# A change to a kernel

A Trainium2 kernel in Tile. Each change is traced through the code before it is run; then its result is given, and at the end why.

## The inputs

From the reference program:

~~~python
D_MODEL = 1024
BATCH = 1
SEQ = 512
DEPTH = 1
CHUNK = 64
EPS = 1e-6
MLA_HEADS = 8
MLA_Q_RANK = 384
MLA_KV_RANK = 256
MLA_NOPE = 64
MLA_ROPE = 32
MLA_V = 64
MLA_QK = MLA_NOPE + MLA_ROPE
ROPE_THETA = 10000.0
Q_BLOCK = 128
RWKV_HEADS = 8
RWKV_HEAD = 64
RWKV_DIM = RWKV_HEADS * RWKV_HEAD
W_LORA = 64
A_LORA = 64
G_LORA = 128
LN_X_EPS = 64e-5
MIX_WIDTH = MLA_HEADS * MLA_V + RWKV_DIM
MLA_COLS = MLA_Q_RANK + MLA_KV_RANK + MLA_ROPE
RWKV_COLS = 3 * RWKV_DIM + W_LORA + A_LORA + G_LORA
IN_COLS = MLA_COLS + RWKV_COLS
MLA_SPLITS = (MLA_Q_RANK, MLA_Q_RANK + MLA_KV_RANK)
RWKV_SPLITS = (RWKV_DIM, 2 * RWKV_DIM, 3 * RWKV_DIM, 3 * RWKV_DIM + W_LORA, 3 * RWKV_DIM + W_LORA + A_LORA)
PEER_HEADS = 8
N_KEYS = 128
N_EXPERTS = N_KEYS * N_KEYS
PEER_DQ = 256
PEER_DHALF = PEER_DQ // 2
PEER_TOPK = 16
TOK_BLOCK = 128
kernel_name = "hybrid_mla_rwkv7_peer_block"
~~~

The reference program's inputs, by name, type and shape:

~~~text
x: float32 [1, 512, 1024]
positions: int32 [1, 512]
g_mix: float32 [1, 1024]
w_in: float32 [1, 1024, 2464]
rwkv_mu: float32 [1, 1792]
g_cq: float32 [1, 384]
g_ckv: float32 [1, 256]
w_uq: float32 [1, 384, 768]
w_uk: float32 [1, 256, 512]
w_uv: float32 [1, 256, 512]
g_qnorm: float32 [1, 96]
g_knorm: float32 [1, 96]
g_attn_out: float32 [1, 512]
w0: float32 [1, 512]
w2: float32 [1, 64, 512]
a0: float32 [1, 512]
a2: float32 [1, 64, 512]
g2: float32 [1, 128, 512]
k_k: float32 [1, 512]
k_a: float32 [1, 512]
r_k: float32 [1, 8, 64]
ln_x_w: float32 [1, 512]
ln_x_b: float32 [1, 512]
w_o: float32 [1, 1024, 1024]
g_ffn: float32 [1, 1024]
w_pq: float32 [1, 1024, 2048]
sub_keys: float32 [1, 8, 2, 128, 128]
expert_u: float32 [1, 16384, 1024]
expert_v: float32 [1, 16384, 1024]
~~~

## The kernel

This version passes the check below.

~~~python
import math
from contextlib import ExitStack
import concourse.bass as bass
import concourse.tile as tile
from concourse import mybir
from concourse._compat import with_exitstack
F32 = mybir.dt.float32
BF16 = mybir.dt.bfloat16
I32 = mybir.dt.int32
U32 = mybir.dt.uint32
AF = mybir.ActivationFunctionType
OP = mybir.AluOpType
AX = mybir.AxisListType
PSUM = bass.MemoryType.PSUM
P = 128
D = 1024
S = 512
NB = S // P
NB_RUN = NB
KC = D // P
C = 64
EPS = 1e-6
QR, KVR, ROPE, NOPE, QK = 384, 256, 32, 64, 96
H = 8
RW = 512
LNX_EPS = 64e-5
TOPK = 16
NEG = -3.0e38
MASKED = -1.0e30
LD = -0.5 * math.exp(-0.5)
TWO_PI = (6.28125, 0.0019350051879882812, 3.0199157663e-07)
CV = {}
_n = 0
for _name, _w in (("g_mix", 8), ("mu", 14), ("w0", 4), ("a0", 4), ("k_k", 4), ("k_a", 4), ("r_k", 4),
                  ("g_cq", 3), ("g_ckv", 2), ("ln_w", 4), ("ln_b", 4), ("g_ao", 4), ("g_ffn", 8)):
    CV[_name] = (_n, _n + _w)
    _n += _w
NCV = _n
RV = {}
_n = 0
for _name, _w in (("g_ffn", D), ("g_qn", QK), ("g_kn", QK)):
    RV[_name] = (_n, _n + _w)
    _n += _w
NRV = _n
RUNS = [(a, TOPK // (a + 1)) for a in range(TOPK)]
NCAND = sum(n for _, n in RUNS)
T4, T2, WS, GA = 14, 24, 4, 4
GROUP = 32
GATHERED = (0, 1)
DENSE = (2, 3)
HALF = 64
SUB = 16
TAP = None
MARK = None
def mark(nc, label):
    if MARK is not None:
        MARK.append((label, nc.get_next_instruction_name()))
def tap(nc, name, ap):
    if TAP is not None and name in TAP:
        nc.sync.dma_start(TAP[name], ap)
@with_exitstack
def layer_kernel(ctx: ExitStack, tc: tile.TileContext, x, pos, cvec, rvec, w_mla, w_rwkv, w_uq, w_ukv, lora_g2,
                 w_o, w_pq, keys, expert_ut, expert_u, expert_v, out):
    nc = tc.nc
    con = ctx.enter_context(tc.tile_pool(name="con", bufs=1))
    gp = ctx.enter_context(tc.tile_pool(name="gp", bufs=1))
    dp = ctx.enter_context(tc.tile_pool(name="dp", bufs=1, space=bass.MemoryType.DRAM))
    psp = ctx.enter_context(tc.tile_pool(name="psp", bufs=8, space=PSUM))
    early = ctx.enter_context(ExitStack())
    pre = early.enter_context(tc.tile_pool(name="pre", bufs=1))
    wk = early.enter_context(tc.tile_pool(name="wk", bufs=1))
    mm, act, V, G = nc.tensor.matmul, nc.scalar.activation, nc.vector, nc.gpsimd
    cnt = [0]
    def bank(parts=P):
        cnt[0] += 1
        return psp.tile([P, 512], F32, tag="ps", name=f"ps{cnt[0]}")
    def sb(shape, tag, bufs=1, dt=F32):
        cnt[0] += 1
        return wk.tile(shape, dt, tag=tag, name=f"{tag}{cnt[0]}", bufs=bufs)
    def big(*shape, parts=P, dt=F32):
        n = math.prod(shape)
        t = sb([P, D], "t4", T4)[:parts, :n]
        names = "abcd"[:len(shape)]
        if len(shape) == 1:
            return t
        return t.rearrange(f"p ({' '.join(names)}) -> p {' '.join(names)}", **dict(zip(names[1:], shape[1:])))
    def med(*shape, parts=P):
        n = math.prod(shape)
        t = sb([P, 512], "t2", T2)[:parts, :n]
        names = "abcd"[:len(shape)]
        if len(shape) == 1:
            return t
        return t.rearrange(f"p ({' '.join(names)}) -> p {' '.join(names)}", **dict(zip(names[1:], shape[1:])))
    def cst(shape, name, dt=F32, pool=pre):
        return pool.tile(shape, dt, name=name)
    def gb(shape, tag, bufs=1, dt=F32):
        cnt[0] += 1
        return gp.tile(shape, dt, tag=tag, name=f"{tag}{cnt[0]}", bufs=bufs)
    def load_x(b):
        t = big(D)
        nc.sync.dma_start(t, x[b * P:(b + 1) * P, :])
        return t
    x0 = load_x(0)
    cv = cst([P, NCV], "cv")
    nc.sync.dma_start(cv, cvec)
    def col(name, i=None):
        a, b = CV[name]
        return cv[:, a:b] if i is None else cv[:, a + i:a + i + 1]
    rv = cst([P, NRV], "rv")
    def row(name):
        a, b = RV[name]
        return rv[:, a:b]
    def late_loads():
        nc.sync.dma_start(rv, rvec.to_broadcast([P, NRV]))
    jp = cst([P, P], "jp", I32)
    G.iota(jp, pattern=[[1, P]], base=0, channel_multiplier=-1)
    ident = cst([P, P], "ident", pool=con)
    V.tensor_scalar(ident, jp, 0.0, None, op0=OP.is_equal)
    colj = med(C).bitcast(I32)
    G.iota(colj, pattern=[[1, C]], base=0, channel_multiplier=0)
    rowi = med(C).bitcast(I32)
    G.iota(rowi, pattern=[[0, C]], base=0, channel_multiplier=1)
    V.tensor_scalar(rowi, rowi, C - 1, None, op0=OP.bitwise_and)
    xor_i = med(C).bitcast(I32)
    V.tensor_tensor(xor_i, rowi, colj, op=OP.bitwise_xor)
    xor_f = med(C)
    V.tensor_copy(xor_f, xor_i)
    dlt = med(C)
    V.tensor_tensor(dlt, rowi, colj, op=OP.subtract)
    eye = cst([P, C], "eye")
    V.tensor_scalar(eye, dlt, 0.0, None, op0=OP.is_equal)
    low = cst([P, C], "low")
    V.tensor_scalar(low, dlt, 0.0, None, op0=OP.is_gt)
    upp = cst([P, C], "upp")
    V.tensor_scalar(upp, dlt, 0.0, None, op0=OP.is_lt)
    bdm = cst([P, 2, C], "bdm")
    V.memset(bdm, 0.0)
    V.memset(bdm[0:C, 0, :], 1.0)
    V.memset(bdm[C:P, 1, :], 1.0)
    bones = bdm.rearrange("p a b -> p (a b)")
    LEVELS = [1, 2, 4, 8, 16, 32]
    lmask, lmask_bd = {}, {}
    lev1t = med(C)
    for b in LEVELS:
        m = cst([P, C], f"lm{b}", BF16)
        V.tensor_scalar(m, xor_f, float(b), None, op0=OP.is_ge)
        V.scalar_tensor_tensor(m, xor_f, float(2 * b), m, op0=OP.is_lt, op1=OP.mult)
        if b == 1:
            V.tensor_tensor(lev1t, m, upp, op=OP.mult)
        V.tensor_tensor(m, m, low, op=OP.mult)
        V.tensor_tensor(m, m, eye, op=OP.add)
        lmask[b] = m
        if b > 1:
            mb = cst([P, 2, C], f"lmb{b}", BF16)
            V.tensor_tensor(mb, m[:, None, :].to_broadcast([P, 2, C]), bdm, op=OP.mult)
            lmask_bd[b] = mb
    mmask = cst([P, 2, C], "mmask")
    V.tensor_copy(mmask[:, 0, :], upp)
    V.tensor_tensor(mmask[:, 1, :], upp, eye, op=OP.add)
    predl = cst([P, 2, C], "predl", I32)
    V.tensor_tensor(predl, upp[:, None, :].to_broadcast([P, 2, C]), bdm, op=OP.mult)
    pred1 = cst([P, C], "pred1", I32)
    V.tensor_copy(pred1, lev1t)
    eyebd = cst([P, 2, C], "eyebd")
    V.tensor_tensor(eyebd, eye[:, None, :].to_broadcast([P, 2, C]), bdm, op=OP.mult)
    INT = cst([P, H, 2, C], "INT")
    Y1 = cst([P, H, C], "Y1")
    YB = cst([P, H, 2, C], "YB")
    G.memset(YB, 0.0)
    V.tensor_copy(INT, eyebd[:, None].to_broadcast([P, H, 2, C]))
    V.tensor_copy(Y1, eye[:, None].to_broadcast([P, H, C]))
    reset = cst([P, 8, C], "reset", BF16)
    V.memset(reset, 1.0)
    V.memset(reset[:, :, 0:1], 0.0)
    ST = [cst([P, 4, P], f"ST{i}") for i in range(2)]
    for s in ST:
        V.memset(s, 0.0)
    WB = [cst([P, 4, 2, C + 1], f"WB{i}") for i in range(2)]
    for s in WB:
        V.memset(s[:, :, :, 0:1], 1.0)
    mhalf = cst([P, 16], "mhalf")
    V.memset(mhalf, -0.5)
    w0h = cst([P, 4], "w0h")
    V.tensor_scalar(w0h, col("w0"), 0.5, None, op0=OP.mult)
    a0h = cst([P, 4], "a0h")
    V.tensor_scalar(a0h, col("a0"), 0.5, None, op0=OP.mult)
    nka = cst([P, 4], "nka")
    V.tensor_scalar(nka, col("k_a"), -1.0, None, op0=OP.mult)
    omka = cst([P, 4], "omka")
    V.tensor_scalar(omka, col("k_a"), -1.0, 1.0, op0=OP.mult, op1=OP.add)
    ommu = cst([P, 14], "ommu")
    V.tensor_scalar(ommu, col("mu"), -1.0, 1.0, op0=OP.mult, op1=OP.add)
    qmask = cst([1, P], "qmask")
    V.memset(qmask, 0.0)
    V.memset(qmask[:, 0:C], 1.0)
    kmask = cst([1, C], "kmask")
    V.memset(kmask, MASKED)
    iotap = cst([P, P], "iotap", pool=con)
    G.iota(iotap, pattern=[[1, P]], base=0, channel_multiplier=0, allow_small_or_imprecise_dtypes=True)
    nd = len(DENSE) * P
    i1T = cst([P, nd], "i1T", pool=con)
    i2T = cst([P, nd], "i2T", pool=con)
    gT = cst([P, nd], "gT", pool=con)
    x2d = dp.tile([NB, P, D], F32, name="x2d")
    h2r = dp.tile([NB, P, D], F32, name="h2r")
    h2d = dp.tile([P, KC, nd], F32, name="h2d")
    iotac = cst([P, NCAND], "iotac")
    G.iota(iotac, pattern=[[1, NCAND]], base=0, channel_multiplier=0, allow_small_or_imprecise_dtypes=True)
    posi = cst([P, NB], "posi", I32)
    nc.sync.dma_start(posi, pos)
    cs = cst([P, NB, 2, 16], "cs")
    invf = cst([P, 16], "invf")
    for j in range(16):
        V.memset(invf[:, j:j + 1], float(10000.0 ** (-j / 16.0)))
    posf = cst([P, NB], "posf")
    V.tensor_copy(posf, posi)
    ang = cst([P, NB, 16], "ang")
    V.tensor_tensor(ang, posf[:, :, None].to_broadcast([P, NB, 16]), invf[:, None, :].to_broadcast([P, NB, 16]),
                    op=OP.mult)
    kr = cst([P, NB, 16], "kr")
    red = cst([P, NB, 16], "red")
    for i, ph in ((0, 0.25), (1, 0.0)):
        V.tensor_scalar(kr, ang, 1.0 / (2 * math.pi), ph, op0=OP.mult, op1=OP.add)
        V.tensor_scalar(kr, kr, 12582912.0, None, op0=OP.add)
        V.tensor_scalar(kr, kr, -12582912.0, None, op0=OP.add)
        src = ang
        for c in TWO_PI:
            V.scalar_tensor_tensor(red, kr, -c, src, op0=OP.mult, op1=OP.add)
            src = red
        if ph:
            V.tensor_scalar(red, red, math.pi / 2, None, op0=OP.add)
        V.tensor_scalar(red, red, 3.1415925, -3.1415925, op0=OP.min, op1=OP.max)
        act(cs[:, :, i, :], red, AF.Sin)
    kd = [dp.tile([QK, H, P], F32, name=f"kd{b}") for b in range(NB - 1)]
    vd = [dp.tile([P, RW], F32, name=f"vd{b}") for b in range(NB - 1)]
    def wtile(src):
        w = sb([P, D], "wst", WS)[:, :math.prod(src.shape[1:])]
        if len(src.shape) == 3:
            w = w.rearrange("p (a b) -> p a b", a=src.shape[1])
        nc.sync.dma_start(w, src)
        return w
    def bc(ap, n):
        return ap[:, :, None].to_broadcast([ap.shape[0], ap.shape[1], n])
    def bm(ap, n):
        return ap[:, None, :].to_broadcast([ap.shape[0], n, ap.shape[1]])
    def rstd(ss, n, scale, eps, tag):
        v = sb([P, n], tag + "v")
        V.tensor_scalar(v, ss, scale, eps, op0=OP.mult, op1=OP.add)
        r = sb([P, n], tag + "r")
        G.tensor_tensor(r, v, mhalf[:, :n], op=OP.pow)
        return r
    def square_sum(src, n, acc):
        scr = big(D)
        act(scr[:, :n], src, AF.Square, accum_out=acc)
    def head_squares(src, n, acc, h0=0):
        for i in range(src.shape[1]):
            act(sb([P, QK], "hscr", 2)[:, :n], src[:, i, :], AF.Square, accum_out=acc[:, h0 + i:h0 + i + 1])
    def norm_in(xt, hT, carry):
        ss = sb([P, 1], "ss")
        square_sum(xt, D, ss)
        r = rstd(ss, 1, 1.0 / D, EPS, "nx")
        act(xt, xt, AF.Copy, scale=r)
        if carry is None:
            V.memset(hT[:, :, 0:1], 0.0)
        else:
            V.tensor_copy(hT[:, :, 0:1], carry)
        for i in range(2):
            p = bank()
            for j in range(4):
                nc.tensor.transpose(p[:, j * P:(j + 1) * P], xt[:, (4 * i + j) * P:(4 * i + j + 1) * P], ident)
            V.tensor_tensor(hT[:, 4 * i:4 * i + 4, 1:P + 1], p.rearrange("p (a b) -> p a b", a=4),
                            bc(col("g_mix")[:, 4 * i:4 * i + 4], P), op=OP.mult)
            yield
        carry = sb([P, KC, 1], "carry", 2)
        V.tensor_copy(carry, hT[:, :, P:P + 1])
        return carry
    def rwkv_in(hT):
        pm = {}
        for g, cols in (("x", (12, 13)), ("k", range(4, 8)), ("r", range(4)), ("v", range(8, 12))):
            pm[g] = med(len(cols), P)
            for i, c in enumerate(cols):
                w = wtile(w_rwkv[c])
                p = bank()
                for kc in range(KC):
                    mm(p[:, :P + 1], w[:, kc, :], hT[:, kc, :], start=kc == 0, stop=kc == KC - 1)
                t = pm[g][:, i, :]
                act(t, p[:, 1:P + 1], AF.Copy, scale=ommu[:, c:c + 1])
                V.scalar_tensor_tensor(t, p[:, 0:P], col("mu", c), t, op0=OP.mult, op1=OP.add)
                yield
        return pm
    def mla(b, hT, yT):
        pq, pk = bank(), bank()
        for kc in range(KC):
            w = wtile(w_mla[kc * P:(kc + 1) * P, :])
            mm(pq[:, :QR], hT[:, kc, 1:P + 1], w[:, 0:QR], start=kc == 0, stop=kc == KC - 1)
            mm(pk[:, :KVR + ROPE], hT[:, kc, 1:P + 1], w[:, QR:], start=kc == 0, stop=kc == KC - 1)
            if kc % 2:
                yield
        ss = sb([P, 2], "mss")
        square_sum(pq[:, :QR], QR, ss[:, 0:1])
        square_sum(pk[:, :KVR], KVR, ss[:, 1:2])
        V.tensor_scalar(ss[:, 0:1], ss[:, 0:1], KVR / QR, None, op0=OP.mult)
        r = rstd(ss, 2, 1.0 / KVR, EPS, "ml")
        cq = med(QR)
        act(cq, pq[:, :QR], AF.Copy, scale=r[:, 0:1])
        ckv = med(KVR)
        act(ckv, pk[:, :KVR], AF.Copy, scale=r[:, 1:2])
        kro = sb([P, ROPE], "kro")
        V.tensor_copy(kro, pk[:, KVR:KVR + ROPE])
        yield
        cqT = med(3, P)
        p = bank()
        for j in range(3):
            nc.tensor.transpose(p[:, j * P:(j + 1) * P], cq[:, j * P:(j + 1) * P], ident)
        V.tensor_tensor(cqT, p[:, :QR].rearrange("p (a b) -> p a b", a=3), bc(col("g_cq"), P), op=OP.mult)
        ckT = med(2, P)
        p = bank()
        for j in range(2):
            nc.tensor.transpose(p[:, j * P:(j + 1) * P], ckv[:, j * P:(j + 1) * P], ident)
        V.tensor_tensor(ckT, p[:, :KVR].rearrange("p (a b) -> p a b", a=2), bc(col("g_ckv"), P), op=OP.mult)
        yield
        q = big(H, QK)
        qs = sb([P, H], "qs")
        qps = [bank(), bank()]
        for kc in range(3):
            w = wtile(w_uq[kc * P:(kc + 1) * P, :])
            for i in range(2):
                mm(qps[i][:, :4 * QK], cqT[:, kc, :], w[:, i * 4 * QK:(i + 1) * 4 * QK], start=kc == 0,
                   stop=kc == 2)
            yield
        for i in range(2):
            head_squares(qps[i][:, :4 * QK].rearrange("p (a b) -> p a b", a=4), QK, qs, 4 * i)
        yield
        qr = rstd(qs, H, 1.0 / QK, EPS, "qn")
        for i in range(2):
            V.tensor_tensor(q[:, 4 * i:4 * i + 4, :], qps[i][:, :4 * QK].rearrange("p (a b) -> p a b", a=4),
                            bc(qr[:, 4 * i:4 * i + 4], QK), op=OP.mult)
        yield
        V.tensor_tensor(q, q, bm(row("g_qn"), H), op=OP.mult)
        cos, sin = cs[:, b, 0, :], cs[:, b, 1, :]
        def rope(dst, src, n):
            t1, t2 = src[:, :, 0:16], src[:, :, 16:32]
            c_, s_ = bm(cos, n), bm(sin, n)
            u = med(4, n, 16)
            V.tensor_tensor(u[:, 0], t1, c_, op=OP.mult)
            V.tensor_tensor(u[:, 1], t2, s_, op=OP.mult)
            V.tensor_tensor(u[:, 2], t1, s_, op=OP.mult)
            V.tensor_tensor(u[:, 3], t2, c_, op=OP.mult)
            V.tensor_tensor(dst[:, :, 0:16], u[:, 0], u[:, 1], op=OP.subtract)
            V.tensor_tensor(dst[:, :, 16:32], u[:, 2], u[:, 3], op=OP.add)
        rope(q[:, :, NOPE:], q[:, :, NOPE:], H)
        yield
        kps, vps = bank(), bank()
        for kc in range(2):
            w = wtile(w_ukv[kc * P:(kc + 1) * P, :])
            mm(kps, ckT[:, kc, :], w[:, 0:RW], start=kc == 0, stop=kc == 1)
            mm(vps, ckT[:, kc, :], w[:, RW:], start=kc == 0, stop=kc == 1)
            yield
        vb = med(RW)
        act(vb, vps, AF.Copy)
        k = big(H, QK)
        k3 = kps.rearrange("p (a b) -> p a b", a=H)
        ks = sb([P, H], "ks")
        head_squares(k3, NOPE, ks)
        k2 = sb([P, 1], "k2")
        square_sum(kro, ROPE, k2)
        yield
        V.tensor_scalar(ks, ks, k2, None, op0=OP.add)
        kr_ = rstd(ks, H, 1.0 / QK, EPS, "kn")
        V.tensor_tensor(k[:, :, 0:NOPE], k3, bc(kr_, NOPE), op=OP.mult)
        V.tensor_tensor(k[:, :, 0:NOPE], k[:, :, 0:NOPE], bm(row("g_kn")[:, 0:NOPE], H), op=OP.mult)
        yield
        krg = sb([P, 1, ROPE], "krg")
        V.tensor_tensor(krg[:, 0, :], kro, row("g_kn")[:, NOPE:], op=OP.mult)
        rope(krg, krg, 1)
        V.tensor_tensor(k[:, :, NOPE:], bm(krg[:, 0, :], H), bc(kr_, ROPE), op=OP.mult)
        qT = big(H, P, parts=QK)
        kb = big(H, P, parts=QK)
        for i in range(2):
            p = bank()
            for j in range(4):
                nc.tensor.transpose(p[:QK, j * P:(j + 1) * P], q[:, 4 * i + j, :], ident)
            act(qT[:, 4 * i:4 * i + 4, :], p[:QK].rearrange("p (a b) -> p a b", a=4), AF.Copy, scale=QK ** -0.5)
            yield
            p = bank()
            for j in range(4):
                nc.tensor.transpose(p[:QK, j * P:(j + 1) * P], k[:, 4 * i + j, :], ident)
            act(kb[:, 4 * i:4 * i + 4, :], p[:QK].rearrange("p (a b) -> p a b", a=4), AF.Copy)
            yield
        if b + 1 < NB:
            nc.sync.dma_start(kd[b], kb)
            nc.sync.dma_start(vd[b], vb)
        kTs, vs = [], []
        for j in range(b):
            kTs.append(big(H, P, parts=QK))
            nc.sync.dma_start(kTs[j], kd[j])
            vs.append(med(RW))
            nc.sync.dma_start(vs[j], vd[j])
        kTs.append(kb)
        vs.append(vb)
        nk = (b + 1) * P
        mx = sb([P, H], "mx")
        z = sb([P, H], "z")
        ops = bank()
        prs = {}
        for h in range(H + 1):
            if h < H:
                sps = bank()
                for j in range(b + 1):
                    mm(sps[:, j * P:(j + 1) * P], qT[:, h, :], kTs[j][:, h, :], start=True, stop=j < b)
                mm(sps[:, nk - C:nk], qmask, kmask, start=False, stop=True)
                V.tensor_reduce(mx[:, h:h + 1], sps[:, :nk], axis=AX.X, op=OP.max, negate=True)
                prs[h] = med(S)
                act(prs[h][:, :nk], sps[:, :nk], AF.Exp, bias=mx[:, h:h + 1], accum_out=z[:, h:h + 1])
                yield
            if h:
                pr = prs.pop(h - 1)
                p = bank()
                for j in range(b + 1):
                    nc.tensor.transpose(p[:, j * P:(j + 1) * P], pr[:, j * P:(j + 1) * P], ident)
                prT = med(S)
                act(prT[:, :nk], p[:, :nk], AF.Copy)
                yield
                for j in range(b + 1):
                    mm(ops[:, (h - 1) * C:h * C], prT[:, j * P:(j + 1) * P], vs[j][:, (h - 1) * C:h * C], start=j == 0,
                       stop=j == b)
                yield
        rz = sb([P, H], "rz")
        V.reciprocal(rz, z)
        o3 = ops.rearrange("p (a b) -> p a b", a=H)
        os_ = sb([P, H], "os")
        head_squares(o3, C, os_)
        V.tensor_tensor(os_, os_, rz, op=OP.mult)
        V.tensor_tensor(os_, os_, rz, op=OP.mult)
        yield
        orr = rstd(os_, H, 1.0 / C, EPS, "on")
        V.tensor_tensor(orr, orr, rz, op=OP.mult)
        ya = med(H, C)
        V.tensor_tensor(ya, o3, bc(orr, C), op=OP.mult)
        yield
        yaf = ya.rearrange("p a b -> p (a b)")
        p = bank()
        for j in range(4):
            nc.tensor.transpose(p[:, j * P:(j + 1) * P], yaf[:, j * P:(j + 1) * P], ident)
        for j in range(4):
            act(yT[:, j, :], p[:, j * P:(j + 1) * P], AF.Copy, scale=col("g_ao", j))
    n_chunk = [0]
    def rwkv_chunks(b, pm):
        def c2(t):
            return t.rearrange("p a (c t) -> p a c t", c=2)
        r, k, v = pm["r"], pm["k"], pm["v"]
        lg = wtile(lora_g2)
        lor, g2s = lg[:, :RW], lg[:, RW:]
        tw = sb([C, P], "tw")
        act(tw, pm["x"][0:C, 0, :], AF.Tanh)
        zp, ap = bank(), bank()
        for c in range(4):
            mm(zp[:, c * P:(c + 1) * P], lor[0:C, c * P:(c + 1) * P], tw, start=True, stop=True)
        for c in range(4):
            mm(ap[:, c * P:(c + 1) * P], lor[C:P, c * P:(c + 1) * P], pm["x"][C:P, 0, :], start=True, stop=True)
        yield
        lw = med(4, P)
        na = med(4, P)
        for c in range(4):
            act(lw[:, c, :], zp[:, c * P:(c + 1) * P], AF.Tanh, scale=0.5, bias=w0h[:, c:c + 1])
            act(na[:, c, :], ap[:, c * P:(c + 1) * P], AF.Tanh, scale=0.5, bias=a0h[:, c:c + 1])
        yield
        lwf = lw.rearrange("p a b -> p (a b)")
        V.tensor_scalar(lwf, lwf, 1.0, None, op0=OP.add)
        lc = med(4, P)
        V.tensor_tensor_scan(lc.rearrange("p a b -> p (a b)"), reset.rearrange("p a b -> p (a b)"), lwf, 0.0,
                             op0=OP.mult, op1=OP.add)
        wb = WB[b % 2]
        act(wb[:, :, :, 1:], c2(lc), AF.Exp, scale=LD)
        yield
        iw = med(4, P)
        act(iw, lc, AF.Exp, scale=-LD)
        naf = na.rearrange("p a b -> p (a b)")
        V.tensor_scalar(naf, naf, -0.5, -0.5, op0=OP.mult, op1=OP.add)
        kkr = med(4, P)
        V.tensor_tensor(kkr, k, bc(col("k_k"), P), op=OP.mult)
        sqk = med(4, P)
        act(sqk, kkr, AF.Square)
        yield
        sp = bank()
        mm(sp, bones, sqk.rearrange("p a b -> p (a b)"), start=True, stop=True)
        rn = med(512)
        act(rn, sp, AF.Sqrt)
        V.tensor_scalar(rn, rn, 1e-12, None, op0=OP.max)
        V.reciprocal(rn, rn)
        nkk = med(4, P)
        nkkf = nkk.rearrange("p a b -> p (a b)")
        V.scalar_tensor_tensor(nkkf, kkr.rearrange("p a b -> p (a b)"), -1.0, rn, op0=OP.mult, op1=OP.mult)
        yield
        kp = med(4, P)
        for c in range(4):
            V.tensor_scalar(kp[:, c, :], na[:, c, :], nka[:, c:c + 1], omka[:, c:c + 1], op0=OP.mult, op1=OP.add)
        V.tensor_tensor(kp, kp, k, op=OP.mult)
        yield
        AR = big(4, 2, 2, C)
        BK = big(4, 2, 2, C)
        V.tensor_tensor(AR[:, :, :, 0, :], wb[:, :, :, 0:C], c2(nkk), op=OP.mult)
        V.tensor_tensor(AR[:, :, :, 1, :], wb[:, :, :, 1:], c2(r), op=OP.mult)
        V.tensor_tensor(nkkf, nkkf, naf, op=OP.mult)
        V.tensor_tensor(BK[:, :, :, 0, :], c2(nkk), c2(iw), op=OP.mult)
        V.tensor_tensor(BK[:, :, :, 1, :], c2(kp), c2(iw), op=OP.mult)
        yield
        rk = med(4, P)
        for c in range(4):
            act(rk[:, c, :], r[:, c, :], AF.Copy, scale=col("r_k", c))
        V.tensor_tensor(rk, rk, kp, op=OP.mult)
        bp = bank()
        for c in range(4):
            mm(bp[:, c * P:(c + 1) * P], bones, rk[:, c, :], start=True, stop=True)
        bv = med(4, P)
        V.tensor_tensor(bv, bp.rearrange("p (a b) -> p a b", a=4), v, op=OP.mult)
        yield
        sg = sb([P, P], "sg")
        act(sg, pm["x"][:, 1, :], AF.Tanh, scale=0.5)
        V.tensor_scalar(sg, sg, 0.5, 0.5, op0=OP.mult, op1=OP.add)
        gp_ = bank()
        for c in range(4):
            mm(gp_[:, c * P:(c + 1) * P], g2s[:, c * P:(c + 1) * P], sg, start=True, stop=True)
        gt = med(4, P)
        act(gt, gp_.rearrange("p (a b) -> p a b", a=4), AF.Copy)
        yield
        UV = [med(H, C) for _ in range(2)]
        p = bank()
        for j in range(4):
            nc.tensor.transpose(p[:, j * P:(j + 1) * P], v[:, j, :], ident)
        act(UV[1][C:P].rearrange("p a b -> p (a b)"), p[C:P, :], AF.Copy)
        p = bank()
        for j in range(4):
            mm(p[C:P, j * P:(j + 1) * P], v[:, j, 0:C], ident, start=True, stop=True)
        act(UV[0][C:P].rearrange("p a b -> p (a b)"), p[C:P, :], AF.Copy)
        for u in UV:
            G.memset(u[0:C], 0.0)
        yield
        MT, BKt = [], []
        for c in range(2):
            m = big(4, 2, P)
            for s in range(2):
                p = bank()
                for j in range(4):
                    mm(p[:, j * P:(j + 1) * P], BK[s * C:(s + 1) * C, j, c].rearrange("p g t -> p (g t)"),
                       AR[s * C:(s + 1) * C, j, c].rearrange("p g t -> p (g t)"), start=True, stop=True)
                V.tensor_tensor(m[:, :, s, :], p.rearrange("p (a b) -> p a b", a=4),
                                bm(mmask.rearrange("p a b -> p (a b)"), 4), op=OP.mult)
            MT.append(m)
            yield
        for s in range(2):
            p = bank()
            for j in range(4):
                for c in range(2):
                    mm(p[c * C:(c + 1) * C, j * C:(j + 1) * C], BK[s * C:(s + 1) * C, j, c, 0, :],
                       AR[s * C:(s + 1) * C, j, c, 0, :], start=True, stop=True)
            p3 = p[:, :4 * C].rearrange("p (a b) -> p a b", a=4)
            V.copy_predicated(INT[:, s::2], predl[:, None].to_broadcast([P, 4, 2, C]),
                              p3[:, :, None, :].to_broadcast([P, 4, 2, C]))
            V.copy_predicated(Y1[:, s::2], bm(pred1, 4), p3)
            yield
        BKW = BK.rearrange("p a c g t -> p (a c) (g t)")
        V.tensor_tensor(BKW, BKW, wb.rearrange("p a c t -> p (a c) t")[:, :, C:].to_broadcast([P, 8, 2 * C]), op=OP.mult)
        for c in range(2):
            p = bank()
            for j in range(4):
                nc.tensor.transpose(p[:, j * P:(j + 1) * P], BKW[:, 2 * j + c, :], ident)
            t = med(4, P)
            act(t, p.rearrange("p (a b) -> p a b", a=4), AF.Copy)
            BKt.append(t)
        def stacked(y):
            for c in range(2):
                q = slice(c * C, (c + 1) * C)
                act(YB[q, :, c, :], y[q], AF.Copy)
            return YB
        yield
        Y, Yb = Y1, stacked(Y1)
        X = None
        for lv in LEVELS:
            t1 = bank()
            for h in range(H):
                mm(t1[:, h * C:(h + 1) * C], INT[:, h].rearrange("p a b -> p (a b)"), eye if X is None else X[:, h, :],
                   start=True, stop=True)
            t13 = t1.rearrange("p (a b) -> p a b", a=H)
            if lv == 1:
                X = med(H, C)
                V.tensor_tensor(X, t13, bm(lmask[1], H), op=OP.mult)
                yield
                continue
            t1b = big(H, 2, C)
            V.tensor_tensor(t1b, t13[:, :, None, :].to_broadcast([P, H, 2, C]),
                            lmask_bd[lv][:, None].to_broadcast([P, H, 2, C]), op=OP.mult)
            if lv == LEVELS[-1]:
                break
            t1s = med(H, C)
            V.tensor_tensor(t1s, t13, bm(lmask[lv], H), op=OP.mult)
            yield
            xp, yp = bank(), bank()
            for h in range(H):
                mm(xp[:, h * C:(h + 1) * C], Yb[:, h].rearrange("p a b -> p (a b)"), t1s[:, h, :], start=True, stop=True)
            for h in range(H):
                mm(yp[:, h * C:(h + 1) * C], t1b[:, h].rearrange("p a b -> p (a b)"), Y[:, h, :], start=True, stop=True)
            X = med(H, C)
            V.tensor_copy(X, xp.rearrange("p (a b) -> p a b", a=H))
            yp3 = yp.rearrange("p (a b) -> p a b", a=H)
            Y = med(H, C)
            act(Y, yp3, AF.Copy)
            Yb = stacked(yp3)
            yield
        p = bank()
        for h in range(H):
            mm(p[:, h * C:(h + 1) * C], t1b[:, h].rearrange("p a b -> p (a b)"), Y[:, h, :], start=True, stop=True)
        yield
        YF = med(H, C)
        act(YF, p.rearrange("p (a b) -> p a b", a=H), AF.Copy)
        return AR, BKt, MT, UV, YF, wb, bv, gt
    def rwkv_scan(b, AR, BKt, MT, UV, YF, wb, bv, gt, yT):
        yp = bank()
        for c in range(2):
            g = n_chunk[0]
            n_chunk[0] += 1
            s0, s1 = ST[g % 2], ST[(g + 1) % 2]
            xr = bank()
            rows = slice(c * C, (c + 1) * C)
            for j in range(4):
                if g:
                    mm(xr[rows, j * P:(j + 1) * P], AR[:, j, c, 0, :], s0[:, j, :], start=True, stop=False,
                       skip_group_check=True)
                for s in range(2):
                    h = 2 * j + s
                    mm(xr[rows, h * C:(h + 1) * C], MT[c][:, j, s, 0:C], UV[c][:, h, :], start=not g, stop=bool(s),
                       skip_group_check=True)
            yield
            xs = med(H, C)
            V.tensor_copy(xs[rows], xr[rows].rearrange("p (a b) -> p a b", a=H))
            up = bank()
            for h in range(H):
                mm(up[0:C, h * C:(h + 1) * C], YF[rows, h, :], xs[rows, h, :], start=True, stop=True)
            yield
            V.tensor_copy(UV[c][0:C], up[0:C].rearrange("p (a b) -> p a b", a=H))
            for j in range(4):
                if g:
                    mm(yp[rows, j * P:(j + 1) * P], AR[:, j, c, 1, :], s0[:, j, :], start=True, stop=False,
                       skip_group_check=True)
                for s in range(2):
                    h = 2 * j + s
                    mm(yp[rows, h * C:(h + 1) * C], MT[c][:, j, s, C:P], UV[c][:, h, :], start=not g, stop=bool(s),
                       skip_group_check=True)
            yield
            if b == NB - 1 and c == 1:
                break
            sp = bank()
            for j in range(4):
                mm(sp[:, j * P:(j + 1) * P], BKt[c][:, j, :], UV[c][:, 2 * j:2 * j + 2, :].rearrange("p a b -> p (a b)"),
                   start=True, stop=True)
            sd = med(4, P)
            V.tensor_tensor(sd, s0, wb[:, :, c, C:].to_broadcast([P, 4, P]), op=OP.mult)
            sp3 = sp.rearrange("p (a b) -> p a b", a=4)
            for s in range(2):
                q = slice(s * C, (s + 1) * C)
                V.tensor_tensor(s1[q, :, q], sd[q, :, q], sp3[q, :, q], op=OP.add)
            yield
        y3 = yp.rearrange("p (a b) -> p a b", a=H)
        mean = sb([P, H], "mean")
        V.tensor_reduce(mean, y3, axis=AX.X, op=OP.add)
        V.tensor_scalar(mean, mean, 1.0 / C, None, op0=OP.mult)
        yc = med(H, C)
        V.tensor_tensor(yc, y3, bc(mean, C), op=OP.subtract)
        ys = sb([P, H], "ys")
        head_squares(yc, C, ys)
        yield
        yr = rstd(ys, H, 1.0 / C, LNX_EPS, "gn")
        V.tensor_tensor(yc, yc, bc(yr, C), op=OP.mult)
        ycf = yc.rearrange("p a b -> p (a b)")
        p = bank()
        for j in range(4):
            nc.tensor.transpose(p[:, j * P:(j + 1) * P], ycf[:, j * P:(j + 1) * P], ident)
        yield
        zl = med(4, P)
        for j in range(4):
            act(zl[:, j, :], p[:, j * P:(j + 1) * P], AF.Identity, scale=col("ln_w", j), bias=col("ln_b", j))
        V.tensor_tensor(zl, zl, bv, op=OP.add)
        V.tensor_tensor(yT[:, 4:8, :], zl, gt, op=OP.mult)
    def out_proj(b, yT):
        xt = load_x(b)
        ps = [bank(), bank()]
        for kc in range(KC):
            w = wtile(w_o[kc * P:(kc + 1) * P, :])
            for n in range(2):
                mm(ps[n], yT[:, kc, :], w[:, n * 512:(n + 1) * 512], start=kc == 0, stop=kc == KC - 1)
            yield
        for n in range(2):
            xx = xt[:, n * 512:(n + 1) * 512]
            V.tensor_tensor(xx, xx, ps[n], op=OP.add)
        nc.sync.dma_start(x2d[b], xt)
        return xt
    def norm_ffn(b, xt, h2T):
        ss = sb([P, 1], "ss")
        square_sum(xt, D, ss)
        r = rstd(ss, 1, 1.0 / D, EPS, "nf")
        if b in GATHERED:
            V.scalar_tensor_tensor(xt, xt, r, row("g_ffn"), op0=OP.mult, op1=OP.mult)
            nc.sync.dma_start(h2r[b], xt)
        else:
            act(xt, xt, AF.Copy, scale=r)
        for i in range(2):
            p = bank()
            for j in range(4):
                nc.tensor.transpose(p[:, j * P:(j + 1) * P], xt[:, (4 * i + j) * P:(4 * i + j + 1) * P], ident)
            p3 = p.rearrange("p (a b) -> p a b", a=4)
            if b in GATHERED:
                act(h2T[:, 4 * i:4 * i + 4, :], p3, AF.Copy)
            else:
                V.tensor_tensor(h2T[:, 4 * i:4 * i + 4, :], p3, bc(col("g_ffn")[:, 4 * i:4 * i + 4], P), op=OP.mult)
            yield
        if b in DENSE:
            i = DENSE.index(b)
            nc.sync.dma_start(h2d[:, :, i * P:(i + 1) * P], h2T)
    def top16(items, n):
        scr = [sb([P, P], "tscr", 4)[:, :n] for _ in items]
        for (v, i, src) in items:
            V.max(v[:, 0:8], src)
        for (v, i, src) in items:
            V.max_index(i[:, 0:8], v[:, 0:8], src)
        for (v, i, src), t in zip(items, scr):
            V.match_replace(t, v[:, 0:8], src, NEG)
        for (v, i, src), t in zip(items, scr):
            V.max(v[:, 8:16], t)
        for (v, i, src), t in zip(items, scr):
            V.max_index(i[:, 8:16], v[:, 8:16], t)
    def route(b, h2T):
        tv = sb([P, 2 * H, TOPK], "tv")
        ti = sb([P, 2 * H, TOPK], "ti", dt=U32)
        for g in range(4):
            qp = med(4, P)
            for j in range(4):
                w = wtile(w_pq[4 * g + j])
                p = bank()
                for kc in range(KC):
                    mm(p[:, :P], w[:, kc, :], h2T[:, kc, :], start=kc == 0, stop=kc == KC - 1)
                act(qp[:, j, :], p[:, :P], AF.Copy)
                yield
            sk = wtile(keys[:, g * 4:g * 4 + 4, :])
            p = bank()
            for j in range(4):
                mm(p[:, j * P:(j + 1) * P], qp[:, j, :], sk[:, j, :], start=True, stop=True)
            sc = med(4, P)
            act(sc, p.rearrange("p (a b) -> p a b", a=4), AF.Copy)
            yield
            top16([(tv[:, 4 * g + j], ti[:, 4 * g + j], sc[:, j]) for j in range(4)], P)
        yield
        tf = sb([P, 2 * H, TOPK], "tf")
        V.tensor_copy(tf, ti)
        t4 = tf.rearrange("p (h s) k -> p h s k", s=2)
        V.tensor_scalar(t4[:, :, 0, :], t4[:, :, 0, :], float(P), None, op0=OP.mult)
        v4 = tv.rearrange("p (h s) k -> p h s k", s=2)
        cs_ = med(H, NCAND)
        ci = med(H, NCAND)
        off = 0
        a = 0
        while a < TOPK:
            n = RUNS[a][1]
            m = sum(1 for _, nn in RUNS if nn == n) if n <= 2 else 1
            for dst, src in ((cs_, v4), (ci, t4)):
                if m == 1:
                    V.tensor_tensor(dst[:, :, off:off + n], src[:, :, 1, 0:n],
                                    src[:, :, 0, a:a + 1].to_broadcast([P, H, n]), op=OP.add)
                else:
                    V.tensor_tensor(dst[:, :, off:off + m * n].rearrange("p h (m n) -> p h m n", n=n),
                                    src[:, :, 0, a:a + m, None].to_broadcast([P, H, m, n]),
                                    src[:, :, 1, None, 0:n].to_broadcast([P, H, m, n]), op=OP.add)
            off += m * n
            a += m
        yield
        top = sb([P, H, TOPK], "top")
        pi = sb([P, H, TOPK], "pi", dt=U32)
        for g in range(2):
            top16([(top[:, h], pi[:, h], cs_[:, h]) for h in range(4 * g, 4 * g + 4)], NCAND)
            yield
        pf = sb([P, H * TOPK], "pf")
        V.tensor_copy(pf, pi.rearrange("p h k -> p (h k)"))
        idf = sb([P, H * TOPK], "idf")
        for j in range(H * TOPK):
            V.scalar_tensor_tensor(sb([P, NCAND], "jscr", 2), iotac, pf[:, j:j + 1], ci[:, j // TOPK], op0=OP.is_equal,
                                   op1=OP.mult, accum_out=idf[:, j:j + 1])
            if j % 16 == 15:
                yield
        idx = (gb if b in GATHERED else sb)([P, H * TOPK], "idx", 2, dt=I32)
        V.tensor_copy(idx, idf)
        ge = sb([P, H, TOPK], "ge")
        V.tensor_tensor(ge, top, top[:, :, 0:1].to_broadcast([P, H, TOPK]), op=OP.subtract)
        act(ge, ge, AF.Exp)
        gs = sb([P, H], "gs")
        V.tensor_reduce(gs, ge, axis=AX.X, op=OP.add)
        V.reciprocal(gs, gs)
        gate = (gb if b in GATHERED else sb)([P, H, TOPK], "gate", 2)
        V.tensor_tensor(gate, ge, bc(gs, TOPK), op=OP.mult)
        tap(nc, f"idx{b}", idx)
        tap(nc, f"gate{b}", gate.rearrange("p a b -> p (a b)"))
        return idx, gate.rearrange("p a b -> p (a b)")
    def experts(b, idx, gate):
        acc = gb([P, D], "acc")
        nc.sync.dma_start(acc, x2d[b])
        h2 = gb([P, D], "h2")
        nc.sync.dma_start(h2, h2r[b])
        dots = gb([P, H * TOPK], "dots", 2)
        wt = gb([P, H * TOPK], "wt", 2)
        def row_of(table, j):
            t = gb([P, D], "ga", GA)
            G.indirect_dma_start(out=t, out_offset=None, in_=table,
                                 in_offset=bass.IndirectOffsetOnAxis(ap=idx[:, j:j + 1], axis=0))
            return t
        ng = H * TOPK // GROUP
        for g in range(ng + 1):
            for i in range(GROUP):
                if g < ng:
                    j = g * GROUP + i
                    V.scalar_tensor_tensor(gb([P, D], "vscr", dt=BF16), row_of(expert_u, j), 1.0, h2, op0=OP.mult,
                                           op1=OP.mult, accum_out=dots[:, j:j + 1])
                if g:
                    j = (g - 1) * GROUP + i
                    V.scalar_tensor_tensor(acc, row_of(expert_v, j), wt[:, j:j + 1], acc, op0=OP.mult, op1=OP.add)
            if g < ng:
                sl = slice(g * GROUP, (g + 1) * GROUP)
                act(wt[:, sl], dots[:, sl], AF.Gelu)
                V.tensor_tensor(wt[:, sl], wt[:, sl], gate[:, sl], op=OP.mult)
        nc.sync.dma_start(out[b * P:(b + 1) * P, :], acc)
    def transposed_route(b, idx, gate):
        o = DENSE.index(b) * P
        ii = med(2, P).bitcast(I32)
        V.tensor_scalar(ii[:, 0], idx, 7, None, op0=OP.logical_shift_right)
        V.tensor_scalar(ii[:, 1], idx, P - 1, None, op0=OP.bitwise_and)
        fi = med(2, P)
        V.tensor_copy(fi, ii)
        p = bank()
        for j, src in enumerate((fi[:, 0], fi[:, 1], gate)):
            nc.tensor.transpose(p[:, j * P:(j + 1) * P], src, ident)
        for j, dst in enumerate((i1T, i2T, gT)):
            act(dst[:, o:o + P], p[:, j * P:(j + 1) * P], AF.Copy)
    state = {"carry": None}
    hTs, yTs, parts, routed = {}, {}, {}, {}
    def front(b):
        xt = x0 if b == 0 else load_x(b)
        hTs[b] = sb([P, KC, P + 1], "hT", 2)
        state["carry"] = yield from norm_in(xt, hTs[b], state["carry"])
        parts[b] = yield from rwkv_in(hTs[b])
        if b == 0:
            late_loads()
    def chunks(b):
        parts[b] = yield from rwkv_chunks(b, parts[b])
    def latent(b):
        yTs[b] = big(KC, P)
        yield from mla(b, hTs.pop(b), yTs[b])
    def scan(b):
        yield from rwkv_scan(b, *parts.pop(b), yTs[b])
    def back(b):
        xt = yield from out_proj(b, yTs.pop(b))
        h2T = big(KC, P)
        yield from norm_ffn(b, xt, h2T)
        routed[b] = yield from route(b, h2T)
        if b in DENSE:
            transposed_route(b, *routed[b])
    steps = {}
    def run(name, gen, b):
        n = 0
        for _ in gen(b):
            n += 1
            yield f"{name}{b}"
        steps[name, b] = n
    def gate_half(dn, g):
        tiles = [dn.tile([P, nd, SUB], F32, tag="G", name=f"G{g}_{i}", bufs=6) for i in range(HALF // SUB)]
        B = None
        for t0 in range(0, nd, 8):
            if t0 % 16 == 0:
                B = dn.tile([P, 16, HALF], F32, tag="B", name=f"B{g}_{t0}", bufs=2)
                V.tensor_tensor(B, bm(iotap[:, g * HALF:(g + 1) * HALF], 16), bc(i1T[:, t0:t0 + 16], HALF),
                                op=OP.is_equal)
                V.tensor_tensor(B, B, bc(gT[:, t0:t0 + 16], HALF), op=OP.mult)
            A = dn.tile([P, 8, P], F32, tag="A", name=f"A{g}_{t0}", bufs=2)
            V.tensor_tensor(A, bm(iotap, 8), bc(i2T[:, t0:t0 + 8], P), op=OP.is_equal)
            p = bank()
            for j in range(8):
                mm(p[:, j * HALF:(j + 1) * HALF], A[:, j, :], B[:, t0 % 16 + j, :], start=True, stop=True)
            p3 = p.rearrange("p (t i) -> p t i", t=8)
            for i in range(HALF // SUB):
                act(tiles[i][:, t0:t0 + 8, :], p3[:, :, i * SUB:(i + 1) * SUB], AF.Copy)
        return tiles
    def dense():
        dn = ctx.enter_context(tc.tile_pool(name="dn", bufs=1))
        nt = len(DENSE)
        hd = dn.tile([P, KC, nd], F32, name="hd")
        nc.sync.dma_start(hd, h2d)
        po = [[bank(), bank()] for _ in range(nt)]
        gts = {0: gate_half(dn, 0)}
        for e in range(P):
            if e == HALF // 2:
                gts[1] = gate_half(dn, 1)
            u = dn.tile([P, KC, P], F32, tag="u", name=f"u{e}", bufs=3)
            nc.sync.dma_start(u, expert_ut[e])
            v = dn.tile([P, D], F32, tag="v", name=f"v{e}", bufs=3)
            nc.sync.dma_start(v, expert_v[e * P:(e + 1) * P, :])
            p = bank()
            for kc in range(KC):
                mm(p[:, :nd], u[:, kc, :], hd[:, kc, :], start=kc == 0, stop=kc == KC - 1)
            a = dn.tile([P, nd], F32, tag="a", name=f"a{e}", bufs=2)
            act(a, p[:, :nd], AF.Gelu)
            w = dn.tile([P, nd], F32, tag="w", name=f"w{e}", bufs=2)
            g, r = divmod(e, HALF)
            V.tensor_tensor(w, a, gts[g][r // SUB][:, :, r % SUB], op=OP.mult)
            for i in range(nt):
                for n in range(2):
                    mm(po[i][n], w[:, i * P:(i + 1) * P], v[:, n * 512:(n + 1) * 512], start=e == 0, stop=e == P - 1)
        for i, b in enumerate(DENSE):
            xx = dn.tile([P, D], F32, tag="xx", name=f"xx{b}", bufs=2)
            nc.sync.dma_start(xx, x2d[b])
            for n in range(2):
                V.tensor_tensor(xx[:, n * 512:(n + 1) * 512], xx[:, n * 512:(n + 1) * 512], po[i][n], op=OP.add)
            nc.sync.dma_start(out[b * P:(b + 1) * P, :], xx)
    COUNT = {"F": 16, "R": 25, "M": 46, "S": 10, "B": 42}
    GEN = {"F": front, "R": chunks, "M": latent, "S": scan, "B": back}
    def emit(*lanes):
        gens = [[(COUNT[n[0]], n, run(n[0], GEN[n[0]], int(n[1]))) for n in lane if n[1] in "0123"] for lane in lanes]
        total = [sum(x[0] for x in lane) for lane in gens]
        its = [iter([y for y in lane]) for lane in gens]
        cur = [None] * len(gens)
        done = [0] * len(gens)
        live = [i for i in range(len(gens)) if total[i]]
        while live:
            i = min(live, key=lambda i: done[i] / total[i])
            if cur[i] is None:
                nxt = next(its[i], None)
                if nxt is None:
                    live.remove(i)
                    continue
                cur[i] = nxt
            mark(nc, cur[i][1])
            done[i] += 1
            if next(cur[i][2], None) is None:
                cur[i] = None
    emit(["F0"])
    emit(["R0"], ["M0"], ["F1"])
    for b in range(NB):
        emit([f"S{b}"])
        if b + 1 < NB:
            emit([f"R{b + 1}"], [f"M{b + 1}"], [f"B{b}"], ([f"F{b + 2}"] if b + 2 < NB else []))
    emit([f"B{NB - 1}"])
    if MARK is not None:
        print(steps)
    early.close()
    for b in GATHERED[:1]:
        mark(nc, f"experts{b}")
        experts(b, *routed[b])
    mark(nc, "dense")
    dense()
    for b in GATHERED[1:]:
        mark(nc, f"experts{b}")
        experts(b, *routed[b])
def pack(inputs):
    import numpy as np
    a = {k: np.asarray(v) for k, v in inputs.items()}
    def chan(v):
        return v.reshape(-1, P).T
    def tiles(w):
        k, n = w.shape
        return np.ascontiguousarray(w.reshape(k // P, P, n // P, P).transpose(2, 1, 0, 3))
    def rows(w):
        k, n = w.shape
        return np.ascontiguousarray(w.reshape(k // P, P, n).transpose(1, 0, 2))
    w_in = a["w_in"][0]
    mla = QR + KVR + ROPE
    return {
        "x": np.ascontiguousarray(a["x"][0]),
        "pos": np.ascontiguousarray(a["positions"][0].reshape(NB, P).T),
        "cvec": np.ascontiguousarray(np.concatenate(
            [chan(a[n][0].reshape(-1)) for n in ("g_mix", "rwkv_mu", "w0", "a0", "k_k", "k_a", "r_k", "g_cq", "g_ckv",
                                           "ln_x_w", "ln_x_b", "g_attn_out", "g_ffn")],
            axis=1)),
        "rvec": np.concatenate([a[n][0] for n in ("g_ffn", "g_qnorm", "g_knorm")])[None],
        "w_mla": np.ascontiguousarray(w_in[:, :mla]),
        "w_rwkv": tiles(w_in[:, mla:]),
        "w_uq": np.ascontiguousarray(a["w_uq"][0]),
        "w_ukv": np.concatenate([a["w_uk"][0], a["w_uv"][0]], axis=1),
        "lora_g2": np.concatenate([np.concatenate([a["w2"][0], a["a2"][0]], axis=0), a["g2"][0]], axis=1),
        "w_o": np.ascontiguousarray(a["w_o"][0]),
        "w_pq": tiles(a["w_pq"][0]),
        "keys": np.ascontiguousarray(a["sub_keys"][0].reshape(2 * H, P, P).transpose(2, 0, 1)),
        "expert_ut": np.ascontiguousarray(a["expert_u"][0].reshape(P, P, KC, P).transpose(0, 3, 2, 1)),
        "expert_u": np.ascontiguousarray(a["expert_u"][0]),
        "expert_v": np.ascontiguousarray(a["expert_v"][0]),
    }
def kernel(**inputs):
    import numpy as _np
    import concourse.bacc as _bacc
    from concourse.bass_utils import run_bass_kernel_spmd as _run
    nc = _bacc.Bacc("TRN2", target_bir_lowering=False, num_devices=1)
    arrays = {f"in_{k}_dram": v for k, v in pack(inputs).items()}
    args = [nc.dram_tensor(k, v.shape, mybir.dt.from_np(v.dtype), kind="ExternalInput").ap()
            for k, v in arrays.items()]
    args.append(nc.dram_tensor("out_0_dram", (S, D), F32, kind="ExternalOutput").ap())
    with tile.TileContext(nc) as tc:
        layer_kernel(tc, *args)
    r = _run(nc, [arrays], core_ids=[0])
    return r.results[0]["out_0_dram"].reshape(1, S, D)
~~~

## The check

Each version is built for the chip and then run in the instruction-level simulator with its race detector on. The run must end, and the outputs must be finite and agree with the reference within bounds. A version can fail by a data race, a semaphore race, a deadlock, NaN or inf, wrong values, a read of memory that it has not written, or a refusal by the build. The simulator fills memory that was never written with NaN and refuses most reads of bytes that still belong to an earlier tile. Tile gives a tile its slot at its first write; tiles of one tag take their slots in the order in which the code first writes them, while other ready work may be reordered; a deadlock over slots is found when the kernel is built. The race detector takes semaphore waits and drains, with what follows from them, as order. Queue order serves between TensorE's matmuls and transposes, except in the row-tile case below; on another engine it does not order a compute instruction's write after an earlier compute instruction's read, whatever the distance. It also counts as data races, when nothing orders them, two engines on one PSUM bank and 32-partition quadrant, reads included; two matmuls from different row tiles of one tiling mode into one bank and quadrant; and two Pool instructions in which different Q7 cores both read or both write the same 16 partitions, the cores being counted from each operand's start partition. A wait on an engine's compute instruction covers its earlier compute instructions. Most reads of SBUF or PSUM bytes last written under another tensor's name are refused, padding included.

## Change 1, to the kernel above

~~~diff
--- before.py
+++ after.py
@@ -44,7 +44,7 @@
 NRV = _n
 RUNS = [(a, TOPK // (a + 1)) for a in range(TOPK)]
 NCAND = sum(n for _, n in RUNS)
-T4, T2, WS, GA = 14, 24, 4, 4
+T4, T2, WS, GA = 10, 18, 4, 4
 GROUP = 32
 GATHERED = (0, 1)
 DENSE = (2, 3)
@@ -860,13 +860,6 @@
         routed[b] = yield from route(b, h2T)
         if b in DENSE:
             transposed_route(b, *routed[b])
-    steps = {}
-    def run(name, gen, b):
-        n = 0
-        for _ in gen(b):
-            n += 1
-            yield f"{name}{b}"
-        steps[name, b] = n
     def gate_half(dn, g):
         tiles = [dn.tile([P, nd, SUB], F32, tag="G", name=f"G{g}_{i}", bufs=6) for i in range(HALF // SUB)]
         B = None
@@ -916,36 +909,37 @@
             for n in range(2):
                 V.tensor_tensor(xx[:, n * 512:(n + 1) * 512], xx[:, n * 512:(n + 1) * 512], po[i][n], op=OP.add)
             nc.sync.dma_start(out[b * P:(b + 1) * P, :], xx)
-    COUNT = {"F": 16, "R": 25, "M": 46, "S": 10, "B": 42}
-    GEN = {"F": front, "R": chunks, "M": latent, "S": scan, "B": back}
-    def emit(*lanes):
-        gens = [[(COUNT[n[0]], n, run(n[0], GEN[n[0]], int(n[1]))) for n in lane if n[1] in "0123"] for lane in lanes]
-        total = [sum(x[0] for x in lane) for lane in gens]
-        its = [iter([y for y in lane]) for lane in gens]
-        cur = [None] * len(gens)
-        done = [0] * len(gens)
-        live = [i for i in range(len(gens)) if total[i]]
-        while live:
-            i = min(live, key=lambda i: done[i] / total[i])
-            if cur[i] is None:
-                nxt = next(its[i], None)
-                if nxt is None:
-                    live.remove(i)
+    stages = {"F": (front, 16, 30), "R": (chunks, 25, 110), "M": (latent, 46, 95), "S": (scan, 10, 28),
+              "B": (back, 42, 95)}
+    after = {"F": lambda b: [("R", b - 2)], "R": lambda b: [("F", b)], "M": lambda b: [("F", b)],
+             "S": lambda b: [("R", b)], "B": lambda b: [("S", b), ("M", b)]}
+    ready = {}
+    lanes = [[n, 0, 0.0, None] for n in stages]
+    while any(l[1] < NB for l in lanes):
+        best = None
+        for lane in lanes:
+            n, b, t, gen = lane
+            if b == NB:
+                continue
+            if gen is None:
+                deps = [d for d in after[n](b) if d[1] >= 0]
+                if any(d not in ready for d in deps):
                     continue
-                cur[i] = nxt
-            mark(nc, cur[i][1])
-            done[i] += 1
-            if next(cur[i][2], None) is None:
-                cur[i] = None
-    emit(["F0"])
-    emit(["R0"], ["M0"], ["F1"])
-    for b in range(NB):
-        emit([f"S{b}"])
-        if b + 1 < NB:
-            emit([f"R{b + 1}"], [f"M{b + 1}"], [f"B{b}"], ([f"F{b + 2}"] if b + 2 < NB else []))
-    emit([f"B{NB - 1}"])
-    if MARK is not None:
-        print(steps)
+                t = max([t] + [ready[d] for d in deps])
+            if best is None or t < best[0]:
+                best = (t, lane)
+        t, lane = best
+        n, b = lane[:2]
+        fn, count, cost = stages[n]
+        lane[2] = t + cost / count
+        if lane[3] is None:
+            lane[3] = fn(b)
+        mark(nc, f"{n}{b}")
+        try:
+            next(lane[3])
+        except StopIteration:
+            ready[n, b] = t
+            lane[1:] = [b + 1, t, None]
     early.close()
     for b in GATHERED[:1]:
         mark(nc, f"experts{b}")
~~~

### Trace

1. Hunks in order.
 - `T4, T2` go from 14, 24 to 10, 18: slots of tags "t4" (`big`, 4 KiB per partition) and "t2" (`med`, 2 KiB).
 - `steps` and `run` are removed.
 - `emit`, `COUNT`, `GEN` and the phase calls are replaced by one loop over five lanes. Each lane has a virtual time, and `after` gates its start. This alters the code order of all F, R, M, S, B pieces, and so the first-write order of "t4", "t2", "wst" and PSUM tag "ps" (8 banks).

2. Space and semaphores. "t4" loses 4 x 4 KiB and "t2" 6 x 2 KiB, so SBUF only shrinks. Tile issues every semaphore, and no manual wait leaves with `emit`.

3. Are Python names ready when used? `S` needs `parts[b]` from R, which its gate holds, and `yTs[b]` from the start of M. Piece n of a stage runs at start + (n-1)·cost/count.
 - F0 0-30, F1 30-60, F2 140-170, F3 250-280
 - R0 30-140, R1 140-250, R2 250-360, R3 360-470
 - M0 30-125, M1 125-220, M2 220-315, M3 315-410
 - S0 140-168, S1 250-278, S2 360-388, S3 470-495.2
 - B0 168-263, B1 278-373, B2 388-483, B3 495.2-590.2

 M b always starts before S b, so `yTs[b]` exists. B b pops it after both.

4. Is shared state crossed? `hT` has 2 slots. F2 at 140 follows M0 (125), and F3 at 250 follows M1 (220). `WB[b % 2]` is rewritten by R2 after 250, and S0 read it by 168. `ss`, `nxr` and `hscr` are allocated and consumed within one piece. `ST` is touched only by the single S lane, in order.

5. "t4" with 10 slots. `yT` is first written at M's or S's end, not at `big`. Near 298.4 the live tiles are M2 `qT`, `kb` and two `kTs`; R2 `AR`, `BK` and two `MT`; B1 `h2T`, and `xt` until its transposes: at most 10. Near 356.3, M3 has `qT`, `kb` and three `kTs`, plus `yT2` and R2's `AR` and two `MT`: 9. The R2 level-32 `t1b` is consumed in piece 25 (355.6), before M3 loads `kTs`. The tag fits.

6. "t2" with 18 slots, at R2/M2/S1/F3, which the old `emit([f"S{b}"])` kept apart. Code positions:
 - F3: piece 3 (253.8) first writes `pm["x"]`; piece 5 (257.5) `pm["k"]`; piece 9 (265.0) takes the bank for `pm["r"]`.
 - S1: piece 4 (258.4) runs `sp` with `BKt[0]`, `UV[0]`; piece 5 (261.2) `xr` for c=1; piece 6 (264.0) `xs = med(H, C)` and the `up` matmuls.
 - M2: 20 yields precede the head loop. Piece 21 (261.3) loads `vs[0]`, `vs[1]` and writes `prs[0]`; piece 22 (263.37) is `sps` and `prs[1]`; piece 23 (265.4) transposes `prs[0]` into a new bank.
 - R2: piece 4 (263.2) writes `iw`, `kkr`, `sqk`; piece 5 (267.6) is `mm(sp, bones, sqk...)` in a new bank.

7. Live "t2" tiles after R2 piece 4, granting every early release that other ready work allows:
 - F3: `x`, `k` (2).
 - R2: block 2's `k`, `r`, `v`, then `na`, `iw`, `kkr`, `sqk` (7). `lw` is gone after the scan and `lc` after `iw`. Block 2's `x` is counted as freed, since `act(sg, pm["x"][:, 1, :], ...)` needs no new slot of this tag.
 - S1: `BKt[1]`, `UV[1]`, `YF`, `bv`, `gt` (5).
 - M2: `vb`, `vs[0]`, `vs[1]`, `prs[0]` (4).
 - B0: `ci` is last read at 260.7, and its readers need only `jscr`, so 0. B1 has not begun.

 The sum is 18, exactly the slot count.

8. The next "t2" first write is M2's `prs[1]`, the 19th. What could free a slot without it?
 - `prs[0]` is freed by its transposes, whose bank is first written after S1's `up`.
 - `sqk` is freed by R2's `sp` matmul, also a bank later than `up`.
 - `YF` is freed by the same `up` matmuls: `mm(up[0:C, ...], YF[rows, h, :], xs[rows, h, :], ...)`.
 - `up` reads `xs`, a "t2" tile first written after `prs[1]` in code order.
 - `kkr`, `iw`, `na`, `k`, `r`, `v` wait for `rn`, `nkk`, `kp`, `rk`, `bv`, all later "t2" tiles.
 - `UV[1]`, `BKt[1]`, `bv`, `gt` wait for the scan behind `xs`.
 - M2's `vb`, `vs` serve heads up to 7, which need later `prs` tiles.
 - F3's `x`, `k` wait for R3.

 The bank sequence includes, in this order, `sps` (263.37), `up` (264.0), F3's bank (265.0), M2's transposes (265.4), R2's `sp` (267.6). First writes of tag "ps" keep code order, so nothing behind `up` may pass it.

9. Is the cycle closed? `prs[1]` waits for a slot; each release is behind `up` or a later "t2" tile; `up` waits for `xs`; `xs` waits behind `prs[1]`. Free banks do not help, because order blocks, not number. The margin is a single slot: with 19 slots `prs[1]` would be placed, yet `xs` would still be one short.

10. A similar place at 373-374 (R3, M3, S2): 18 live with `sqk`, and `xs` next. There block 3's `x` can be released by `sg`, and no other pm set is held, so it squeezes through. The R1/M1/S0 overlap has the `xs` and `up` of S0's second chunk at 154.0, before M1's head loop at 166.3, so the load is lower.

11. Forecast. Numerics, indices and engine legality are untouched by the diff, and Tile orders accesses. The fault met first is the slot cycle between tags "t2" and "ps" in block 2, found when the kernel is built. The remaining doubt is the exact one-slot margin.

Verdict before the run: it deadlocks (chance of passing: 27 in 100).

### Result

The version deadlocked.

~~~text
DeadlockException: Deadlock detected!
Tile sg1413_5405 (needed by I-5406, InstActivation from kernel.py::519) is waiting for a slot of tag 'sg' of pool 'wk' (bufs=1); all of that tag's slots are held by sg953_3775.
Tile wst904_3584 (needed by I-3585, InstDMACopy from kernel.py::240) is waiting for a slot of tag 'wst' of pool 'wk' (bufs=4); all of that tag's slots are held by wst748_3061, wst889_3498, wst893_3530, wst898_3554.
Tile t2885_3484 (needed by I-3485, InstActivation from kernel.py::414) is waiting for a slot of tag 't2' of pool 'wk' (bufs=18); all of that tag's slots are held by t2342_1531, t2378_1669, t2413_1817, t2447_1951, t2454_1978, t2460_1996, t2513_2219, t2711_2986, t2740_3041, t2781_3165, t2801_3212, t2822_3291, t2867_3431, t2869_3435, t2874_3446, t2881_3471, t2882_3474, t2883_3476.
If the tiles on a line above must be live at the same time, raise bufs= for their tag or give some of them another tag.
  line 994, in kernel: with tile.TileContext(nc) as tc:
~~~

## Trying a fix

Steps 7 to 9 found it: the tile of tag 't2' wanted at line 414, `act(prs[h]...)`, is `prs[1]`; the 18 listed holders match step 7's 18 live tiles. Since 19 slots leave `xs` short, `T2` must exceed 19.

~~~diff
--- before.py
+++ after.py
@@ -45,5 +45,5 @@
 RUNS = [(a, TOPK // (a + 1)) for a in range(TOPK)]
 NCAND = sum(n for _, n in RUNS)
-T4, T2, WS, GA = 10, 18, 4, 4
+T4, T2, WS, GA = 10, 24, 4, 4
 GROUP = 32
 GATHERED = (0, 1)
~~~

With 24 slots `prs[1]` and `xs` are both placed, so `up` runs and frees `YF`. Later recounts of tag "t2" reach about 21, near 366. The two tags take 88 KiB per partition, against 104 KiB in the passing kernel. The five lanes and ten "t4" slots stay. The main risk is "t4", which step 5 counts at exactly ten near 298.4; a miscount there would show as a second deadlock. Passing is more likely. Chance of passing: 80 in 100.

The patched version passed the check.

The run confirms that ten "t4" and 24 "t2" slots carry the five lanes through the check; the patched version was not run on a chip. The patch cures the fault and adds no order. It gives up the whole cut of `T2` but keeps the loop and the cut of `T4`. The later "t2" counts in the forecast were not measured, and no other line called for mending.

## Why change 1 failed

The rule that decides the case is the check's: tiles of one tag are first written in code order. So a waiting tile holds back every later tile of its tag, in "t2" and in "ps" alike, even where another slot or bank is free. Before the change, `emit([f"S{b}"])` issued each scan apart from the other lanes, and `T2` was 24.

On a chip. The build stops while the instructions are being ordered, so no program exists and nothing reaches a chip.

The trace in hindsight. The forecast of a deadlock was right. Steps 6 to 9 decided it: step 7's list of live tiles fits the message, and leaving out block 2's `x` was correct.

Step 9 is false in "The margin is a single slot", repeated in step 11 as "exact one-slot margin". `prs[1]` and `xs` both need slots before `up` can run, so the shortfall is two, as step 9's own next clause implies.

The run of the patched version agrees with step 5, since "t4" passed with ten slots. Step 10's later overlap was passed with 24 "t2" slots; its outcome at 18 was not run. No second fault appeared.

To carry over. When a change interleaves stages differently or cuts `bufs`, list the tiles of the tag live at the tightest overlap, then add each next tile in code order that must be written before any holder can be released, following the PSUM tag's order as well.
